# A change to a kernel

A Trainium2 kernel in Tile. Each change is traced through the code before it is run; then its result is given, and at the end why.

## The inputs

From the reference program:

~~~python
D_MODEL = 2048
BATCH = 1
SEQ = 256
DEPTH = 1
DEC_BATCH = 8
DEC_SEQ = 1
PAST_LEN = 2048
PAGE_SIZE = 128
RET_HEADS = 8
RET_QK_DIM = 128
RET_V_DIM = 256
RET_CHUNK = 128
ROPE_BASE = 10000.0
ATT_HEADS = 16
ATT_KV_HEADS = 4
HEAD_DIM = 128
GROUP = ATT_HEADS // ATT_KV_HEADS
IDX_HEADS = 16
IDX_DIM = 64
IDX_W_SCALE = (IDX_HEADS ** -0.5) * (IDX_DIM ** -0.5)
TOPK_MAX = 256
Q_BLOCK = 128
D_FF = 5632
EPS = 1e-6
RET_QK_W = RET_HEADS * RET_QK_DIM
RET_V_W = RET_HEADS * RET_V_DIM
ATT_Q_W = ATT_HEADS * HEAD_DIM
ATT_KV_W = ATT_KV_HEADS * HEAD_DIM
IDX_Q_W = IDX_HEADS * IDX_DIM
SPLITS = (RET_QK_W, RET_QK_W, RET_V_W, RET_V_W,
          ATT_Q_W, ATT_KV_W, ATT_KV_W,
          IDX_Q_W, IDX_DIM, IDX_HEADS,
          D_MODEL, D_MODEL)
IN_W = sum(SPLITS)
kernel_name = "retention_dsa_gated_macaron_step"
_take = jax.vmap(lambda a, i: a[i])
_drawn_inputs = setup_inputs
def setup_inputs(seed: int = 0) -> dict:
    key = jax.random.key(seed)
    ks = jax.random.split(key, 32)
    n_pages = PAST_LEN // PAGE_SIZE
    used = DEC_BATCH * n_pages
    n_phys = used + max(1, used // 4)
    nrm = lambda k, shape, scale: jax.random.normal(k, shape, jnp.float32) * scale
    gain = lambda k, n: 1.0 + 0.02 * jax.random.normal(k, (DEPTH, n), jnp.float32)
    page_table = jax.random.permutation(ks[0], n_phys)[:used].reshape(DEC_BATCH, n_pages).astype(jnp.int32)
    return {
        "x_prompt": nrm(ks[1], (BATCH, SEQ, D_MODEL), 1.0),
        "x_sample": nrm(ks[2], (DEC_BATCH, DEC_SEQ, D_MODEL), 1.0),
        "state_ret": nrm(ks[3], (DEPTH, DEC_BATCH, RET_HEADS, RET_QK_DIM, RET_V_DIM), 0.1),
        "cache_k": nrm(ks[4], (DEPTH, n_phys, PAGE_SIZE, ATT_KV_HEADS, HEAD_DIM), 1.0),
        "cache_v": nrm(ks[5], (DEPTH, n_phys, PAGE_SIZE, ATT_KV_HEADS, HEAD_DIM), 1.0),
        "cache_idx_k": nrm(ks[6], (DEPTH, n_phys, PAGE_SIZE, IDX_DIM), 1.0),
        "page_table": page_table,
        "ffn1_norm": gain(ks[7], D_MODEL),
        "ffn1_w1": nrm(ks[8], (DEPTH, D_MODEL, 2 * D_FF), D_MODEL ** -0.5),
        "ffn1_w2": nrm(ks[9], (DEPTH, D_FF, D_MODEL), D_FF ** -0.5),
        "mix_norm": gain(ks[10], D_MODEL),
        "w_in": nrm(ks[11], (DEPTH, D_MODEL, IN_W), D_MODEL ** -0.5),
        "q_norm": gain(ks[12], HEAD_DIM),
        "k_norm": gain(ks[13], HEAD_DIM),
        "ret_norm": gain(ks[14], RET_V_DIM),
        "w_ret_out": nrm(ks[15], (DEPTH, RET_V_W, D_MODEL), RET_V_W ** -0.5),
        "w_att_out": nrm(ks[16], (DEPTH, ATT_Q_W, D_MODEL), ATT_Q_W ** -0.5),
        "w_o": nrm(ks[17], (DEPTH, D_MODEL, D_MODEL), D_MODEL ** -0.5),
        "ffn2_norm": gain(ks[18], D_MODEL),
        "ffn2_w1": nrm(ks[19], (DEPTH, D_MODEL, 2 * D_FF), D_MODEL ** -0.5),
        "ffn2_w2": nrm(ks[20], (DEPTH, D_FF, D_MODEL), D_FF ** -0.5),
    }
def setup_inputs(seed=0):
    import zlib
    import numpy as np
    out = dict(_drawn_inputs(seed))
    spreads = {}
    factors = {'ffn1_norm': 4.031,
     'q_norm': 54.154,
     'k_norm': 7.496,
     'ret_norm': 40.842,
     'ffn2_norm': 7.493}
    for name, (base, spread) in spreads.items():
        noise = np.random.default_rng([zlib.crc32(name.encode()), seed]).standard_normal(out[name].shape)
        drawn = base * np.exp(spread * noise) if base else spread * noise
        out[name] = __import__('jax').numpy.asarray(drawn.astype(out[name].dtype))
    for name, factor in factors.items():
        out[name] = (out[name] * factor).astype(out[name].dtype)
    return out
~~~

## The kernel

This version passes the check below.

~~~python
from contextlib import ExitStack
import numpy as np
import concourse.bass as bass
import concourse.tile as tile
from concourse import mybir
from concourse._compat import with_exitstack
F32 = mybir.dt.float32
F32R = mybir.dt.float32r
I32 = mybir.dt.int32
U32 = mybir.dt.uint32
AF = mybir.ActivationFunctionType
ALU = mybir.AluOpType
AX = mybir.AxisListType
PSUM = bass.MemoryType.PSUM
DRAM = bass.MemoryType.DRAM
P = 128
D = 2048
KB = D // P
TP = 256
NB = 8
T = TP + NB
FF = 5632
FB = FF // P
CHUNKS = ((0, 16), (16, 32), (32, 44))
EPS = 1e-6
RH = 8
RV = 256
AH = 16
KVH = 4
IH = 16
ID = 64
PAST = 2048
PG = 128
NPG = PAST // PG
NEG = -3.0e38
BIG = -1.0e30
DEC_KEEP = 256
PRO_KEEP = 64
SCALE = float(128 ** -0.5)
OFF = dict(rq=0, rk=1024, rv=2048, rg=4096, aq=6144, ak=8192, av=8704, iq=9216, ik=10240, gr=10320, ga=12368)
ORDER = (("iq", 8), ("ak", 4), ("av", 4), ("aq", 16), ("rk", 8), ("rq", 8), ("rv", 16), ("gr", 16), ("rg", 16),
         ("ga", 16))
NQ = 24
AHEAD = 1500
BEHIND = 200
CC = {}
_c = 0
for _n, _w in (("ident", 128), ("cos", T), ("sin", T), ("causal", 384), ("kdec", 16), ("bm8", 8), ("rep", 128),
               ("pages", 16)):
    CC[_n] = (_c, _c + _w)
    _c += _w
CW = _c
GC = dict(g1=(0, 16), gm=(16, 32), g2=(32, 48), gq=(48, 49), gk=(49, 50), grn=(50, 52))
GW = 52
def log_decay():
    return np.log1p(-np.exp2(-5.0 - np.arange(RH, dtype=np.float32))).astype(np.float32)
def const_table():
    c = np.zeros((P, CW), np.float32)
    def put(n, a):
        s, e = CC[n]
        c[:a.shape[0], s:e] = a
    put("ident", np.eye(P, dtype=np.float32))
    half = 64
    inv = np.power(np.float32(10000.0), -np.arange(half, dtype=np.float32) / np.float32(half)).astype(np.float32)
    pos = np.concatenate([np.arange(TP), np.full(NB, PAST)]).astype(np.float32)
    ang = inv[:, None] * pos[None, :]
    put("cos", np.concatenate([np.cos(ang)] * 2, 0))
    put("sin", np.concatenate([np.sin(ang), -np.sin(ang)], 0))
    t = np.arange(P)
    s0 = np.where(t[None, :] <= t[:, None], 0.0, NEG)
    s1 = np.where(np.arange(TP)[None, :] <= t[:, None] + P, 0.0, NEG)
    put("causal", np.concatenate([s0, s1], 1))
    lg = log_decay()
    j = np.arange(TP, dtype=np.float32)
    kd = np.exp(lg[None, :] * (TP - 1.0 - j)[:, None])
    put("kdec", kd.reshape(2, P, RH).transpose(1, 0, 2).reshape(P, 16))
    bm = np.zeros((P, NB))
    bm[np.arange(P), np.arange(P) // IH] = 1.0 / 32.0
    put("bm8", bm)
    rep = np.zeros((P, P))
    for b in range(NB):
        rep[b, b * AH:(b + 1) * AH] = 1.0
    for h in range(IH):
        rep[64 + h, h::IH] = 1.0
    put("rep", rep)
    put("pages", np.tile(np.arange(16), (P, 1)))
    return c
def decay_table():
    lg = log_decay()
    i = np.arange(TP, dtype=np.float32)
    rel = i[None, :] - np.arange(P, dtype=np.float32)[:, None]
    m = np.where(rel >= 0, np.exp(lg[:, None, None] * np.maximum(rel, 0.0)[None]), 0.0)
    return m.astype(np.float32)
@with_exitstack
def layer(ctx: ExitStack, tc: tile.TileContext, xT, gains, consts, dmat, didx, pt, state, cidx, ck, cv,
          w1a, w2a, wik, win, wro, wao, wo, w1b, w2b,
          yT, o_st, o_k, o_v, o_ik, o_sts):
    nc = tc.nc
    lg = log_decay()
    g1 = [float(np.exp(v)) for v in lg]
    cpool = ctx.enter_context(tc.tile_pool(name="cpool", bufs=1))
    qpool = ctx.enter_context(tc.tile_pool(name="qpool", bufs=NQ))
    rawp = ctx.enter_context(tc.tile_pool(name="rawp", bufs=4))
    hip = ctx.enter_context(tc.tile_pool(name="hip", bufs=3))
    lop = ctx.enter_context(tc.tile_pool(name="lop", bufs=3))
    work = ctx.enter_context(tc.tile_pool(name="work", bufs=2))
    small = ctx.enter_context(tc.tile_pool(name="small", bufs=2))
    psm = ctx.enter_context(tc.tile_pool(name="psm", bufs=3, space=PSUM))
    psa = ctx.enter_context(tc.tile_pool(name="psa", bufs=4, space=PSUM))
    dpool = ctx.enter_context(tc.tile_pool(name="dpool", bufs=1, space=DRAM))
    cnt = [0]
    def nm(s):
        cnt[0] += 1
        return f"{s}_{cnt[0]}"
    def quad(dt=F32, shape=(P, 4, T), s="q"):
        return qpool.tile(list(shape), dt, tag="q", name=nm(s))
    def quads(n, dt=F32, s="q"):
        return [quad(dt, s=s) for _ in range(n)]
    def wt(s="w", shape=(P, T), dt=F32, tag="w", bufs=8):
        return work.tile(list(shape), dt, tag=tag, name=nm(s), bufs=bufs)
    def mt(s, shape=(P, 384), dt=F32):
        return work.tile(list(shape), dt, tag="m", name=nm(s), bufs=9)
    def st(shape, dt=F32, tag="s", bufs=4):
        return small.tile(list(shape), dt, tag=tag, name=nm(tag), bufs=bufs)
    def aux():
        return psa.tile([P, 512], F32, tag="aux", name=nm("aux"))
    class Blocks:
        def __init__(self, n, dt=F32, s="b"):
            self.n, self.dt, self.s, self.t = n, dt, s, {}
        def __getitem__(self, i):
            q = i // 4
            if q not in self.t:
                self.t[q] = quad(self.dt, s=self.s)
            return self.t[q][:, i % 4, :]
    G = cpool.tile([P, GW], F32, name="G")
    nc.scalar.dma_start(G, gains)
    X = Blocks(KB, s="x")
    for q in range(4):
        X[4 * q]
        nc.scalar.dma_start(X.t[q], xT[:, 4 * q:4 * q + 4, :])
    C = cpool.tile([P, CW], F32, name="C")
    nc.scalar.dma_start(C, consts)
    def cc(n):
        if n in GC:
            s, e = GC[n]
            return G[:, s:e]
        s, e = CC[n]
        return C[:, s:e]
    ident = cc("ident")
    onesD = cpool.tile([P, P], F32, name="onesD")
    nc.vector.memset(onesD, 1.0 / D)
    ones128 = cpool.tile([P, P], F32, name="ones128")
    nc.vector.memset(ones128, 1.0 / 128)
    ones256 = cpool.tile([P, P], F32, name="ones256")
    nc.vector.memset(ones256, 1.0 / 256)
    ones1 = cpool.tile([P, P], F32, name="ones1")
    nc.vector.memset(ones1, 1.0)
    epst = cpool.tile([P, 1], F32, name="epst")
    nc.vector.memset(epst, EPS)
    ptb = cpool.tile([P, NB, NPG], I32, name="ptb")
    nc.scalar.dma_start(ptb, bass.AP(tensor=pt.tensor, offset=pt.offset, ap=[[0, P], [NPG, NB], [1, NPG]]))
    ptf = cpool.tile([P, NB, NPG], F32, name="ptf")
    nc.vector.tensor_copy(ptf, ptb)
    did = cpool.tile([P, 1], F32, name="did")
    nc.scalar.dma_start(did, didx)
    kix = cpool.tile([P, 4, NPG], I32, name="kix")
    for s in range(2):
        r = slice(64 * s, 64 * s + 64)
        nc.vector.tensor_scalar(kix[r], ptf[r, s::2, :], 64.0, did[r], op0=ALU.mult, op1=ALU.add)
    xs = dpool.tile([P, KB, T], F32, name="xs")
    gs = dpool.tile([2, KB, P, T], F32, name="gs")
    ats = dpool.tile([P, AH, TP], F32, name="atsd")
    vs = dpool.tile([NB, RH * RV], F32, name="vs")
    def ahead():
        return tc.high_priority(offset=AHEAD)
    lo_turn = [0]
    lo_pool = [0]
    def mblock(src, nk, hi, lo, m=P):
        ps = psm.tile([P, 512], F32, tag="ps", name=nm("ps"))
        for c0 in range(0, nk, 8):
            n = min(8, nk - c0)
            wr = rawp.tile([P, 8, P], F32, tag="wr", name=nm("wr"))
            wh = hip.tile([P, 8, P], F32R, tag="wh", name=nm("wh"))
            wl = lop.tile([P, 8, P], F32R, tag="wl", name=nm("wl"))
            lo_turn[0] += 1
            eng = nc.gpsimd if lo_pool[0] and lo_turn[0] % lo_pool[0] == 0 else nc.vector
            with ahead():
                nc.sync.dma_start(wr[:, :n, :m], src[:, c0:c0 + n, :])
                nc.scalar.activation(wh[:, :n, :m], wr[:, :n, :m], AF.Copy)
                eng.tensor_sub(wl[:, :n, :m], wr[:, :n, :m], wh[:, :n, :m])
            for k in range(n):
                g = c0 + k
                nc.tensor.matmul(ps[:m, :T], wh[:, k, :m], hi[g], start=g == 0, stop=False)
                nc.tensor.matmul(ps[:m, :T], wh[:, k, :m], lo[g], start=False, stop=False)
                nc.tensor.matmul(ps[:m, :T], wl[:, k, :m], hi[g], start=False, stop=g == nk - 1)
        return ps[:m, :T]
    def newton(y, ms, t):
        nc.vector.tensor_tensor(t, y, y, op=ALU.mult)
        nc.vector.scalar_tensor_tensor(t, t, -0.5, ms, op0=ALU.mult, op1=ALU.mult)
        nc.vector.scalar_tensor_tensor(y, t, 1.5, y, op0=ALU.add, op1=ALU.mult)
    def newton_pool(y, ms, t):
        y3 = mt("y3", ms.shape)
        nc.scalar.activation(ms, ms, AF.Copy, scale=-0.5)
        nc.scalar.activation(y3, y, AF.Copy, scale=1.5)
        nc.gpsimd.tensor_mul(t, y, y)
        nc.gpsimd.tensor_mul(t, t, ms)
        nc.gpsimd.tensor_mul(t, t, y)
        nc.gpsimd.tensor_add(y, t, y3)
    def rsqrt(src, y, ms, t):
        nc.vector.tensor_scalar(ms, src, EPS, None, op0=ALU.add)
        nc.scalar.activation(t, ms, AF.Sqrt)
        nc.vector.reciprocal(y, t)
        newton(y, ms, t)
    class Norm:
        def __init__(self, gain):
            self.gain = cc(gain)
            self.hi = Blocks(KB, F32R, "hi")
            self.lo = Blocks(KB, F32R, "lo")
            self.acc = wt("acc", tag="acc", bufs=2)
        def add(self, k, x):
            g = self.gain[:, k:k + 1]
            nc.scalar.activation(self.hi[k], x, AF.Copy, scale=g)
            nc.vector.scalar_tensor_tensor(self.lo[k], x, g, self.hi[k], op0=ALU.mult, op1=ALU.subtract)
        def square(self, k, x):
            if k == 0:
                nc.scalar.activation(self.acc, x, AF.Square)
            else:
                sq = wt("sq")
                nc.scalar.activation(sq, x, AF.Square)
                nc.gpsimd.tensor_add(self.acc, self.acc, sq)
        def done(self):
            ps = aux()
            nc.tensor.matmul(ps[:, :T], onesD, self.acc, start=True, stop=True)
            ms, t = wt("ms"), wt("t")
            self.rstd = wt("rstd", tag="rstd", bufs=2)
            rsqrt(ps[:, :T], self.rstd, ms, t)
            return self.rstd
    def split(v, hi, lo):
        nc.scalar.activation(hi, v, AF.Copy)
        nc.vector.tensor_sub(lo, v, hi)
    def ffn(norm, w1, w2, out):
        for ci, (j0, j1) in enumerate(CHUNKS):
            n = j1 - j0
            hh, hl = Blocks(n, F32R, "hh"), Blocks(n, F32R, "hl")
            for j in range(j0, j1):
                pg = mblock(w1[2 * j], KB, norm.hi, norm.lo)
                if j == 0:
                    rstd = norm.done()
                g = wt("g")
                nc.vector.tensor_mul(g, pg, rstd)
                s = wt("s")
                nc.scalar.activation(s, g, AF.Silu)
                s2 = wt("s2")
                nc.gpsimd.tensor_mul(s2, s, rstd)
                pu = mblock(w1[2 * j + 1], KB, norm.hi, norm.lo)
                h = wt("h")
                nc.vector.tensor_mul(h, pu, s2)
                split(h, hh[j - j0], hl[j - j0])
            for m in range(KB):
                ps = mblock(w2[m][:, j0:j1, :], n, hh, hl)
                out(m, ps, ci == len(CHUNKS) - 1)
    norm = Norm("g1")
    for k in range(KB):
        norm.add(k, X[k])
    for k in range(KB):
        norm.square(k, X[k])
    mixn = Norm("gm")
    def out1(m, ps, last):
        with ahead():
            nc.vector.scalar_tensor_tensor(X[m], ps, 0.5, X[m], op0=ALU.mult, op1=ALU.add)
        if last:
            with ahead():
                mixn.add(m, X[m])
                mixn.square(m, X[m])
            if m % 4 == 3:
                nc.scalar.dma_start(xs[:, m - 3:m + 1, :], X.t[m // 4])
    ffn(norm, w1a, w2a, out1)
    lo_pool[0] = 2
    KT = [[quad(shape=(P, 1024 + h), s="kt") for h in range(2)] for _ in range(4)]
    kt_order = [(p, 8 * h + i) for h in range(2) for p in range(4) for i in range(8)]
    def load_kt(n):
        for _ in range(n):
            p, pg = kt_order.pop(0)
            o = (pg % 8) * PG
            nc.gpsimd.indirect_dma_start(out=KT[p][pg // 8][:, o:o + PG], out_offset=None, in_=cidx,
                                         in_offset=bass.IndirectOffsetOnAxis(ap=kix[:, p, pg:pg + 1], axis=0))
    def mixblock(src, m=P):
        return mblock(src, KB, mixn.hi, mixn.lo, m)
    blocks = {}
    b0 = 0
    for n, c in ORDER:
        for i in range(c):
            blocks[n, i] = win[b0]
            b0 += 1
    ps = mixblock(wik, 80)
    rstd = mixn.done()
    cosr = wt("cosr", tag="cosr", bufs=1)
    sinr = wt("sinr", tag="sinr", bufs=1)
    nc.gpsimd.tensor_mul(cosr, cc("cos"), rstd)
    nc.gpsimd.tensor_mul(sinr, cc("sin"), rstd)
    ik2 = wt("ik2", tag="ik2", bufs=1)
    nc.vector.tensor_mul(ik2[:64], ps[:64], rstd[:64])
    iw = wt("iw", tag="iw", bufs=1)
    nc.vector.tensor_mul(iw[64:80], ps[64:80], rstd[64:80])
    nc.scalar.activation(ik2[64:], ik2[:64], AF.Copy)
    nc.scalar.dma_start(o_ik, ik2[:64])
    IQ = Blocks(8, s="iq")
    for i in range(8):
        ps = mixblock(blocks["iq", i])
        nc.vector.tensor_mul(IQ[i], ps, rstd)
        load_kt(8)
    tasks, slow = [], []
    owed = [0.0, 0.0]
    def run_one(q):
        while q:
            try:
                with tc.high_priority(offset=-BEHIND):
                    next(q[0])
                return
            except StopIteration:
                q.pop(0)
    def step(n=1.0, m=0.0):
        for i, (q, r) in enumerate(((tasks, n), (slow, m))):
            owed[i] += r
            while owed[i] >= 1.0:
                owed[i] -= 1.0
                run_one(q)
    def drain(q):
        while q:
            run_one(q)
    pbias = wt("pbias", shape=(P, 384), tag="pbias", bufs=1)
    def prompt_index():
        pw = aux()
        wtok = st([P, 2, IH], tag="wtok", bufs=1)
        for tt in range(2):
            nc.tensor.transpose(pw[:, IH * tt:IH * tt + IH], iw[64:80, P * tt:P * tt + P], ident[64:80, 64:80])
        nc.vector.tensor_scalar(wtok.rearrange("p a b -> p (a b)"), pw[:, :2 * IH], 1.0 / 32.0, None, op0=ALU.mult)
        sc = mt("isc")
        cur = cc("causal")
        for h in range(IH):
            r = slice(64 * (h % 2), 64 * (h % 2) + 64)
            pi = aux()
            for tt, c0, n in ((0, 0, 128), (1, 128, 256)):
                nc.tensor.matmul(pi[:, c0:c0 + n], IQ[h // 2][r, P * tt:P * tt + P], ik2[r, :n], start=True, stop=True)
            rl = mt("rl")
            nc.scalar.activation(rl, pi[:, :384], AF.Relu)
            for tt, c0, n in ((0, 0, 128), (1, 128, 256)):
                nc.vector.scalar_tensor_tensor(sc[:, c0:c0 + n], rl[:, c0:c0 + n], wtok[:, tt, h:h + 1],
                                               cur[:, c0:c0 + n], op0=ALU.mult, op1=ALU.add)
            cur = sc
            yield
        wk = mt("iwk")
        for tt, c0, n in ((0, 0, 128), (1, 128, 256)):
            src = sc
            for r in range(PRO_KEEP // 8):
                m8 = st([P, 8], tag="m8")
                nc.vector.max(m8, src[:, c0:c0 + n])
                nc.vector.match_replace(out=wk[:, c0:c0 + n], in_to_replace=m8, in_values=src[:, c0:c0 + n],
                                        imm_value=NEG)
                src = wk
                if r % 4 == 3:
                    yield
        nc.vector.tensor_tensor(pbias, wk, sc, op=ALU.is_equal)
        nc.vector.tensor_scalar(pbias, pbias, NEG, None, op0=ALU.mult)
        yield
    dec = {}
    def decode_index():
        for p in range(4):
            for s in range(2):
                r = slice(64 * s, 64 * s + 64)
                nc.vector.tensor_copy(KT[p][1][r, 1024:1025], ik2[r, TP + 2 * p + s:TP + 2 * p + s + 1])
        qs = st([P, NB, IH], tag="qs", bufs=1)
        nc.vector.memset(qs, 0.0)
        for s in range(2):
            for par in range(2):
                for hq in range(2):
                    IQ[4 * hq]
                    src = IQ.t[hq][64 * par:64 * par + 64, :, TP + s::2].rearrange("p h b -> p b h")
                    nc.vector.tensor_copy(qs[64 * s:64 * s + 64, s::2, 8 * hq + par:8 * hq + 8:2], src)
        qz = st([P, 4, NB, IH], tag="qz", bufs=1)
        nc.vector.memset(qz, 0.0)
        for p in range(4):
            nc.vector.tensor_copy(qz[:, p, 2 * p:2 * p + 2, :], qs[:, 2 * p:2 * p + 2, :])
        pw = aux()
        nc.tensor.matmul(pw[:, :NB], cc("rep")[64:80], iw[64:80, TP:], start=True, stop=True)
        w8 = st([P, NB], tag="w8", bufs=1)
        nc.vector.tensor_mul(w8, pw[:, :NB], cc("bm8"))
        S8 = wt("S8", shape=(NB, PAST + 1), tag="S8", bufs=1)
        yield
        for c0, n in ((0, 512), (512, 512), (1024, 512), (1536, 513)):
            pi = aux()
            for a, w in (((0, min(n, 512)), (512, 1)) if n > 512 else ((0, n),)):
                if a == 512:
                    pi = aux()
                half, o = (0, c0) if c0 < 1024 else (1, c0 - 1024)
                for p in range(4):
                    nc.tensor.matmul(pi[:, :w], qz[:, p].rearrange("p b h -> p (b h)"),
                                     KT[p][half][:, o + a:o + a + w], start=p == 0, stop=p == 3)
                rl = mt("drl", (P, 512))
                nc.scalar.activation(rl[:, :w], pi[:, :w], AF.Relu)
                p8 = aux()
                nc.tensor.matmul(p8[:NB, :w], w8, rl[:, :w], start=True, stop=True)
                nc.scalar.activation(S8[:, c0 + a:c0 + a + w], p8[:NB, :w], AF.Copy)
                yield
        iu = st([NB, DEC_KEEP], U32, tag="iu", bufs=1)
        for r in range(DEC_KEEP // 8):
            m8 = st([NB, 8], tag="m88")
            nc.vector.max(m8, S8)
            nc.vector.max_index(iu[:, 8 * r:8 * r + 8], m8, S8)
            if r < DEC_KEEP // 8 - 1:
                nc.vector.match_replace(out=S8, in_to_replace=m8, in_values=S8, imm_value=NEG)
            yield
        uf = st([NB, DEC_KEEP], tag="uf", bufs=1)
        nc.vector.tensor_copy(uf, iu)
        b8 = st([NB, DEC_KEEP + 1], tag="b8", bufs=1)
        nc.vector.tensor_scalar(b8[:, :DEC_KEEP], uf, PAST - 0.5, BIG, op0=ALU.is_ge, op1=ALU.mult)
        mx = st([NB, 1], tag="mx8")
        nc.vector.tensor_reduce(mx, uf, axis=AX.X, op=ALU.max)
        nc.vector.tensor_scalar(b8[:, DEC_KEEP:], mx, PAST - 0.5, BIG, op0=ALU.is_lt, op1=ALU.mult)
        pb = aux()
        nc.tensor.matmul(pb[:, :DEC_KEEP + 1], cc("rep")[:NB], b8, start=True, stop=True)
        dbias = wt("dbias", tag="dbias", bufs=1)[:, :DEC_KEEP + 1]
        nc.scalar.activation(dbias, pb[:, :DEC_KEEP + 1], AF.Copy)
        pi = aux()
        for tt in range(2):
            nc.tensor.transpose(pi[:, NB * tt:NB * tt + NB], uf[:, P * tt:P * tt + P], ident[:NB, :NB])
        idc = st([P, 16], tag="idc", bufs=1)
        nc.vector.tensor_scalar(idc, pi[:, :16], PAST - 1.0, None, op0=ALU.min)
        ii = st([P, 16], I32, tag="ii", bufs=1)
        nc.vector.tensor_copy(ii, idc)
        nc.vector.tensor_single_scalar(ii, ii, 7, op=ALU.arith_shift_right)
        pgf = st([P, 16], tag="pgf", bufs=1)
        nc.vector.tensor_copy(pgf, ii)
        oh = st([P, 16, NPG], tag="oh", bufs=1)
        nc.vector.tensor_tensor(oh, cc("pages")[:, None, :].to_broadcast([P, 16, NPG]),
                                pgf[:, :, None].to_broadcast([P, 16, NPG]), op=ALU.is_equal)
        for tt in range(2):
            nc.vector.tensor_mul(oh[:, NB * tt:NB * tt + NB], oh[:, NB * tt:NB * tt + NB], ptf)
        ph = st([P, 16], tag="ph", bufs=1)
        nc.vector.tensor_reduce(ph, oh, axis=AX.X, op=ALU.add)
        nc.vector.tensor_sub(ph, ph, pgf)
        rowi = st([P, 16], I32, tag="rowi", bufs=1)
        nc.vector.scalar_tensor_tensor(rowi, ph, float(PG), idc, op0=ALU.mult, op1=ALU.add)
        dec.update(rowi=rowi, dbias=dbias)
        yield
    KN = Blocks(KVH, s="kn")
    VN = quad(shape=(P, 2, 512), s="vn")
    QN = Blocks(AH, s="qn")
    ATS = st([P, AH, NB], tag="ats", bufs=1)
    QS = st([P, AH, NB], tag="qsmp", bufs=1)
    KS = st([P, KVH, NB], tag="ksmp", bufs=1)
    VSELF = st([P, KVH, NB], tag="vself", bufs=1)
    def qknorm(raw, gain, mul):
        for i in (0, 2):
            ss, y, t = (mt(n, (P, 2, T)) for n in ("ss", "y", "t"))
            for j in range(2):
                sq = wt("sq")
                nc.scalar.activation(sq, raw[:, i + j, :], AF.Square)
                pq = aux()
                nc.tensor.matmul(pq[:, :T], ones128, sq, start=True, stop=True)
                nc.scalar.activation(ss[:, j, :], pq[:, :T], AF.Identity, bias=epst)
            nc.scalar.activation(t, ss, AF.Sqrt)
            nc.vector.reciprocal(y, t)
            newton_pool(y, ss, t)
            r = raw[:, i:i + 2, :]
            nc.vector.scalar_tensor_tensor(r, r, gain, y, op0=ALU.mult, op1=ALU.mult)
            if mul is not None:
                nc.vector.tensor_scalar(r, r, mul, None, op0=ALU.mult)
    def k_task():
        qknorm(KN.t[0], cc("gk"), None)
        nc.scalar.dma_start(o_k, KN.t[0])
        nc.vector.tensor_copy(KS, KN.t[0][:, :, TP:])
        yield
    def v_task(VT):
        nc.scalar.dma_start(o_v, VT)
        nc.vector.tensor_copy(VSELF, VT[:, :, TP:])
        for tt in range(2):
            pv = aux()
            for i in range(4):
                nc.tensor.transpose(pv[:, P * i:P * i + P], VT[:, i, P * tt:P * tt + P], ident)
            nc.scalar.activation(VN[:, tt, :], pv, AF.Copy)
        yield
    def q_task(g):
        qknorm(QN.t[g], cc("gq"), SCALE)
        nc.vector.tensor_copy(QS[:, 4 * g:4 * g + 4, :], QN.t[g][:, :, TP:])
        yield
    def prompt_attention(g):
        kn = KN[g]
        sm = {}
        mx = st([P, 8], tag="pmx")
        for i in range(4):
            h = 4 * g + i
            pa = aux()
            for tt, c0, n in ((0, 0, 128), (1, 128, 256)):
                nc.tensor.matmul(pa[:, c0:c0 + n], QN[h][:, P * tt:P * tt + P], kn[:, :n], start=True, stop=True)
            s = mt("psc")
            nc.vector.tensor_add(s, pa[:, :384], pbias)
            for tt, c0, n in ((0, 0, 128), (1, 128, 256)):
                nc.vector.tensor_reduce(mx[:, 2 * i + tt:2 * i + tt + 1], s[:, c0:c0 + n], axis=AX.X, op=ALU.max)
            sm[i] = s
            yield
        nm8 = st([P, 8], tag="pnm")
        nc.vector.tensor_scalar(nm8, mx, -1.0, None, op0=ALU.mult)
        sums = st([P, 8], tag="psum8")
        for i in range(4):
            for tt, c0, n in ((0, 0, 128), (1, 128, 256)):
                c = 2 * i + tt
                nc.scalar.activation(sm[i][:, c0:c0 + n], sm[i][:, c0:c0 + n], AF.Exp, bias=nm8[:, c:c + 1],
                                     accum_out=sums[:, c:c + 1])
        rc = st([P, 8], tag="prc")
        nc.vector.reciprocal(rc, sums)
        yield
        for i in range(4):
            h = 4 * g + i
            pp = sm[i]
            for tt, c0, n in ((0, 0, 128), (1, 128, 256)):
                c = 2 * i + tt
                nc.vector.tensor_scalar(pp[:, c0:c0 + n], pp[:, c0:c0 + n], rc[:, c:c + 1], None, op0=ALU.mult)
            pT = aux()
            for a in range(3):
                nc.tensor.transpose(pT[:, P * a:P * a + P], pp[:, P * a:P * a + P], ident)
            pts = mt("pts")
            nc.scalar.activation(pts, pT[:, :384], AF.Copy)
            po = aux()
            vsl = slice(P * g, P * g + P)
            nc.tensor.matmul(po[:, :P], VN[:, 0, vsl], pts[:, :P], start=True, stop=True)
            nc.tensor.matmul(po[:, P:TP], VN[:, 0, vsl], pts[:, P:2 * P], start=True, stop=False)
            nc.tensor.matmul(po[:, P:TP], VN[:, 1, vsl], pts[:, 2 * P:], start=False, stop=True)
            at = wt("att")
            nc.scalar.activation(at[:, :TP], po[:, :TP], AF.Copy)
            nc.scalar.dma_start(ats[:, h, :], at[:, :TP])
            yield
    def gather(src, b, s):
        t = quad(shape=(P, 2, 512), s=s)
        for tt in range(2):
            c = NB * tt + b
            nc.gpsimd.indirect_dma_start(out=t[:, tt, :], out_offset=None, in_=src,
                                         in_offset=bass.IndirectOffsetOnAxis(ap=dec["rowi"][:, c:c + 1], axis=0))
        return t
    def decode_attention():
        sT = psa.tile([P, 512], F32, tag="sT", name=nm("sT"), bufs=1)
        own = st([P, NB, KVH, 4], tag="own", bufs=1)
        for g in range(KVH):
            nc.vector.tensor_mul(own[:, :, g, :].rearrange("p b i -> p i b"), QS[:, 4 * g:4 * g + 4, :],
                                 KS[:, g:g + 1, :].to_broadcast([P, 4, NB]))
        yield
        for b in range(NB):
            kb = gather(ck, b, "kb")
            for tt in range(2):
                pk = aux()
                for g in range(KVH):
                    nc.tensor.transpose(pk[:, P * g:P * g + P], kb[:, tt, P * g:P * g + P], ident)
                kt = mt("dkt", (P, 512))
                nc.scalar.activation(kt, pk, AF.Copy)
                for g in range(KVH):
                    o = 128 * tt + 16 * b + 4 * g
                    nc.tensor.matmul(sT[:, o:o + 4], kt[:, P * g:P * g + P], QS[:, 4 * g:4 * g + 4, b],
                                     start=True, stop=True)
            yield
        sTs = mt("sTs", (P, TP))
        nc.scalar.activation(sTs, sT[:, :TP], AF.Copy)
        pd = aux()
        for tt in range(2):
            nc.tensor.transpose(pd[:, P * tt:P * tt + P], sTs[:, P * tt:P * tt + P], ident)
        nc.tensor.matmul(pd[:, TP:TP + 1], own.rearrange("p b g i -> p (b g i)"), ones1[:, :1], start=True, stop=True)
        sd = mt("sd", (P, DEC_KEEP + 1))
        nc.vector.tensor_add(sd, pd[:, :DEC_KEEP + 1], dec["dbias"])
        mx = st([P, 1], tag="dmx")
        nc.vector.tensor_reduce(mx, sd, axis=AX.X, op=ALU.max)
        nc.vector.tensor_scalar(mx, mx, -1.0, None, op0=ALU.mult)
        sm = st([P, 1], tag="dsm")
        nc.scalar.activation(sd, sd, AF.Exp, bias=mx, accum_out=sm)
        rc = st([P, 1], tag="drc")
        nc.vector.reciprocal(rc, sm)
        nc.vector.tensor_scalar(sd, sd, rc, None, op0=ALU.mult)
        pp = aux()
        for tt in range(2):
            nc.tensor.transpose(pp[:, P * tt:P * tt + P], sd[:, P * tt:P * tt + P], ident)
        pts = mt("dpt", (P, TP))
        nc.scalar.activation(pts, pp[:, :TP], AF.Copy)
        dg = mt("dg", (P, P))
        nc.vector.tensor_scalar(dg, ident, sd[:, DEC_KEEP:], None, op0=ALU.mult)
        pw = aux()
        nc.tensor.matmul(pw[:, :P], ones1, dg, start=True, stop=True)
        ow = mt("ow", (P, NB, KVH, 4))
        pw4 = pw[:, :P].rearrange("p (b g i) -> p b g i", b=NB, g=KVH)
        for g in range(KVH):
            nc.vector.tensor_mul(ow[:, :, g, :], pw4[:, :, g, :], VSELF[:, g, :, None].to_broadcast([P, NB, 4]))
        yield
        oT = psa.tile([P, 512], F32, tag="sT", name=nm("oT"), bufs=1)
        for b in range(NB):
            vb = gather(cv, b, "vb")
            for g in range(KVH):
                o = 16 * b + 4 * g
                for tt in range(2):
                    nc.tensor.matmul(oT[:, o:o + 4], vb[:, tt, P * g:P * g + P],
                                     pts[:, P * tt + o:P * tt + o + 4], start=tt == 0, stop=tt == 1)
            yield
        oT4 = oT[:, :P].rearrange("p (b g i) -> p g i b", b=NB, g=KVH)
        for g in range(KVH):
            nc.vector.tensor_add(ATS[:, 4 * g:4 * g + 4, :], oT4[:, g], ow[:, :, g, :].rearrange("p b i -> p i b"))
        yield
    tasks.append(prompt_index())
    slow.append(decode_index())
    for i in range(4):
        ps = mixblock(blocks["ak", i])
        nc.vector.tensor_mul(KN[i], ps, rstd)
        step(1, 1.5)
    tasks.insert(0, k_task())
    VT = quad(s="vt")
    for i in range(4):
        ps = mixblock(blocks["av", i])
        nc.vector.tensor_mul(VT[:, i, :], ps, rstd)
        step(2, 0.5)
    tasks.insert(0, v_task(VT))
    for i in range(AH):
        ps = mixblock(blocks["aq", i])
        nc.vector.tensor_mul(QN[i], ps, rstd)
        if i % 4 == 3:
            tasks.insert(0, q_task(i // 4))
        step(1.5, 0.5)
    drain(tasks)
    for g in range(KVH):
        tasks.append(prompt_attention(g))
    RK = Blocks(RH, s="rk")
    RQ = Blocks(RH, s="rq")
    def rotary(ps, out, mul):
        a, b = wt("ra"), wt("rb")
        nc.vector.scalar_tensor_tensor(a, ps, mul, cosr, op0=ALU.mult, op1=ALU.mult)
        nc.vector.scalar_tensor_tensor(b[:64], ps[64:], mul, sinr[64:], op0=ALU.mult, op1=ALU.mult)
        nc.vector.scalar_tensor_tensor(b[64:], ps[:64], mul, sinr[:64], op0=ALU.mult, op1=ALU.mult)
        nc.gpsimd.tensor_add(out, a, b)
    for i in range(RH):
        ps = mixblock(blocks["rk", i])
        rotary(ps, RK[i], SCALE)
        step(1, 0.5)
    for i in range(RH):
        ps = mixblock(blocks["rq", i])
        rotary(ps, RQ[i], 1.0)
        step(1, 0.5)
    VR = [quad(shape=(P, 2, 512), s="vr") for _ in range(4)]
    for i in range(16):
        ps = mixblock(blocks["rv", i])
        v = wt("rv")
        nc.vector.tensor_mul(v, ps, rstd)
        pv = aux()
        for tt in range(2):
            nc.tensor.transpose(pv[:, P * tt:P * tt + P], v[:, P * tt:P * tt + P], ident)
        nc.tensor.transpose(pv[:NB, TP:TP + P], v[:, TP:], ident)
        nc.scalar.activation(VR[i // 4][:, :, P * (i % 4):P * (i % 4) + P],
                             pv[:, :TP].rearrange("p (a b) -> p a b", a=2), AF.Copy)
        if i % 4 == 0:
            v8 = mt("v8", (NB, 512))
        nc.scalar.activation(v8[:, P * (i % 4):P * (i % 4) + P], pv[:NB, TP:TP + P], AF.Copy)
        if i % 4 == 3:
            nc.scalar.dma_start(vs[:, 512 * (i // 4):512 * (i // 4) + 512], v8)
        step(1.5, 0.5)
    drain(tasks)
    slow.append(decode_attention())
    RO = Blocks(16, s="ro")
    def retention_decode():
        po = psa.tile([P, RH, 2, NB], F32, tag="sT", name=nm("pod"), bufs=1)
        for b in range(NB):
            for hf in range(2):
                sb = quad(shape=(P, 4, RV), s="sb")
                nc.scalar.dma_start(sb, state[b, 4 * hf:4 * hf + 4].rearrange("h d e -> d h e"))
                vb = quad(shape=(P, 4, RV), s="vbc")
                nc.scalar.dma_start(vb.rearrange("p h e -> p (h e)"),
                                    vs[b:b + 1, 1024 * hf:1024 * hf + 1024].to_broadcast([P, 1024]))
                for i in range(4):
                    h = 4 * hf + i
                    kv = mt("kv", (P, RV))
                    nc.scalar.activation(kv, vb[:, i, :], AF.Copy, scale=RK[h][:, TP + b:TP + b + 1])
                    nc.vector.scalar_tensor_tensor(sb[:, i, :], sb[:, i, :], g1[h], kv, op0=ALU.mult, op1=ALU.add)
                    for e in range(2):
                        nc.tensor.matmul(po[:, h, e, b:b + 1], sb[:, i, P * e:P * e + P],
                                         RQ[h][:, TP + b:TP + b + 1], start=True, stop=True)
                nc.scalar.dma_start(o_sts[b, 4 * hf:4 * hf + 4].rearrange("h d e -> d h e"), sb)
                yield
        for h in range(RH):
            for e in range(2):
                nc.vector.tensor_copy(RO[2 * h + e][:, TP:], po[:, h, e, :])
        yield
    def retention_prompt():
        for h in range(RH):
            dm = mt("dm", (P, TP))
            nc.scalar.dma_start(dm, dmat[h])
            k, q = RK[h], RQ[h]
            v = VR[h // 2]
            o = RV * (h % 2)
            pk = aux()
            for tt in range(2):
                nc.tensor.transpose(pk[:, P * tt:P * tt + P], k[:, P * tt:P * tt + P], ident)
            kd = mt("kd", (P, TP))
            kdec = cc("kdec")
            for tt in range(2):
                nc.scalar.activation(kd[:, P * tt:P * tt + P], pk[:, P * tt:P * tt + P], AF.Copy,
                                     scale=kdec[:, 8 * tt + h:8 * tt + h + 1])
            p_s = aux()
            nc.tensor.matmul(p_s[:, :TP], k[:, :P], q[:, :TP], start=True, stop=True)
            nc.tensor.matmul(p_s[:, TP:TP + P], k[:, P:TP], q[:, P:TP], start=True, stop=True)
            ss = mt("rs")
            nc.vector.tensor_mul(ss[:, :TP], p_s[:, :TP], dm)
            nc.vector.tensor_mul(ss[:, TP:], p_s[:, TP:384], dm[:, :P])
            yield
            for e in range(2):
                po = aux()
                vo = slice(o + P * e, o + P * e + P)
                nc.tensor.matmul(po[:, :TP], v[:, 0, vo], ss[:, :TP], start=True, stop=False)
                nc.tensor.matmul(po[:, P:TP], v[:, 1, vo], ss[:, TP:], start=False, stop=True)
                nc.scalar.activation(RO[2 * h + e][:, :TP], po[:, :TP], AF.Copy)
            pst = aux()
            for tt in range(2):
                nc.tensor.matmul(pst[:, :RV], kd[:, P * tt:P * tt + P], v[:, tt, o:o + RV], start=tt == 0,
                                 stop=tt == 1)
            so = mt("so", (P, RV))
            nc.vector.tensor_copy(so, pst[:, :RV])
            nc.scalar.dma_start(o_st[h], so)
            yield
    def group_norm():
        for hq in range(4):
            ss, y, t = (mt(n, (P, 2, T)) for n in ("ss", "y", "t"))
            for i in range(2):
                h = 2 * hq + i
                pq = aux()
                for e in range(2):
                    sq = wt("sq")
                    nc.scalar.activation(sq, RO[2 * h + e], AF.Square)
                    nc.tensor.matmul(pq[:, :T], ones256, sq, start=e == 0, stop=e == 1)
                nc.scalar.activation(ss[:, i, :], pq[:, :T], AF.Identity, bias=epst)
            nc.scalar.activation(t, ss, AF.Sqrt)
            nc.vector.reciprocal(y, t)
            newton_pool(y, ss, t)
            for i in range(2):
                h = 2 * hq + i
                for e in range(2):
                    nc.vector.scalar_tensor_tensor(RO[2 * h + e], RO[2 * h + e], cc("grn")[:, e:e + 1], y[:, i, :],
                                                   op0=ALU.mult, op1=ALU.mult)
            yield
    tasks += [retention_prompt(), retention_decode(), group_norm()]
    def gate(i, n, which):
        ps = mixblock(blocks[n, i])
        g = wt("g")
        nc.vector.tensor_mul(g, ps, rstd)
        s = wt("s")
        nc.scalar.activation(s, g, AF.Sigmoid)
        nc.scalar.dma_start(gs[which, i], s)
    for i in range(16):
        gate(i, "gr", 0)
        step(2.5, 0.5)
    drain(tasks)
    RHI, RLO = Blocks(16, F32R, "rhi"), Blocks(16, F32R, "rlo")
    for i in range(16):
        ps = mixblock(blocks["rg", i])
        g = wt("g")
        nc.vector.tensor_mul(g, ps, rstd)
        s = wt("s")
        nc.scalar.activation(s, g, AF.Silu)
        r = wt("r")
        nc.gpsimd.tensor_mul(r, s, RO[i])
        split(r, RHI[i], RLO[i])
        step(0, 1.0)
    for i in range(16):
        gate(i, "ga", 1)
        step(0, 1.0)
    drain(slow)
    MG = Blocks(16, s="mg")
    AHI, ALO = Blocks(16, F32R, "ahi"), Blocks(16, F32R, "alo")
    MHI, MLO = Blocks(16, F32R, "mhi"), Blocks(16, F32R, "mlo")
    def sgate(which, i):
        t = wt("sg", tag="sg", bufs=3)
        nc.scalar.dma_start(t, gs[which, i])
        return t
    ATT = Blocks(16, s="att")
    for q in range(4):
        ATT[4 * q]
        nc.scalar.dma_start(ATT.t[q][:, :, :TP], ats[:, 4 * q:4 * q + 4, :])
        nc.gpsimd.tensor_copy(ATT.t[q][:, :, TP:], ATS[:, 4 * q:4 * q + 4, :])
    for m in range(KB):
        ps = mblock(wro[m], 16, RHI, RLO)
        nc.vector.tensor_mul(MG[m], ps, sgate(0, m))
        split(ATT[m], AHI[m], ALO[m])
    for m in range(KB):
        ps = mblock(wao[m], 16, AHI, ALO)
        t = wt("at")
        nc.vector.tensor_mul(t, ps, sgate(1, m))
        t2 = wt("at2")
        nc.gpsimd.tensor_add(t2, t, MG[m])
        split(t2, MHI[m], MLO[m])
    lo_pool[0] = 0
    X = Blocks(KB, s="x")
    for q in range(4):
        X[4 * q]
        nc.scalar.dma_start(X.t[q], xs[:, 4 * q:4 * q + 4, :])
    norm = Norm("g2")
    for m in range(KB):
        ps = mblock(wo[m], 16, MHI, MLO)
        nc.vector.tensor_add(X[m], ps, X[m])
        with ahead():
            norm.add(m, X[m])
            norm.square(m, X[m])
    def out2(m, ps, last):
        nc.vector.scalar_tensor_tensor(X[m], ps, 0.5, X[m], op0=ALU.mult, op1=ALU.add)
        if last:
            nc.scalar.dma_start(yT[:, m, :], X[m])
    ffn(norm, w1b, w2b, out2)
_OUTS = (((P, KB, T), "o_y"), ((RH, P, RV), "o_st"), ((P, KVH, T), "o_k"), ((P, KVH, T), "o_v"), ((ID, T), "o_ik"),
         ((NB, RH, P, RV), "o_sts"))
def _blocks(w):
    k, m = w.shape
    return np.ascontiguousarray(w.reshape(k // P, P, m // P, P).transpose(2, 1, 0, 3))
def _layout(inp):
    a = {n: np.asarray(v) for n, v in inp.items()}
    x = np.concatenate([a["x_prompt"][0], a["x_sample"][:, 0]], 0)
    r = {"xT": np.ascontiguousarray(x.reshape(T, KB, P).transpose(2, 1, 0))}
    c = np.zeros((P, GW), np.float32)
    for n, key, w in (("g1", "ffn1_norm", 16), ("gm", "mix_norm", 16), ("g2", "ffn2_norm", 16), ("gq", "q_norm", 1),
                      ("gk", "k_norm", 1), ("grn", "ret_norm", 2)):
        s, e = GC[n]
        c[:, s:e] = a[key][0].reshape(w, P).T
    r["gains"] = c
    r["consts"] = const_table()
    r["dmat"] = decay_table()
    r["didx"] = (np.arange(P) % 64).astype(np.float32)[:, None]
    r["pt"] = a["page_table"]
    r["state"] = a["state_ret"][0]
    r["cidx"] = np.ascontiguousarray(a["cache_idx_k"][0].transpose(0, 2, 1)).reshape(-1, PG)
    r["ck"] = a["cache_k"][0].reshape(-1, KVH * P)
    r["cv"] = a["cache_v"][0].reshape(-1, KVH * P)
    def w1(w):
        return np.ascontiguousarray(w.reshape(KB, P, 2, FB, P).transpose(3, 2, 1, 0, 4)).reshape(2 * FB, P, KB, P)
    r["w1a"] = w1(a["ffn1_w1"][0])
    r["w2a"] = _blocks(a["ffn1_w2"][0])
    w = a["w_in"][0]
    r["wik"] = np.ascontiguousarray(w[:, OFF["ik"]:OFF["ik"] + 80].reshape(KB, P, 80).transpose(1, 0, 2))
    r["win"] = np.concatenate([_blocks(w[:, OFF[n]:OFF[n] + P * k]) for n, k in ORDER], 0)
    r["wro"] = _blocks(a["w_ret_out"][0])
    r["wao"] = _blocks(a["w_att_out"][0])
    r["wo"] = _blocks(a["w_o"][0])
    r["w1b"] = w1(a["ffn2_w1"][0])
    r["w2b"] = _blocks(a["ffn2_w2"][0])
    return r
def kernel(**inputs):
    import concourse.bacc as bacc
    from concourse.bass_utils import run_bass_kernel_spmd
    arrays = {n: np.ascontiguousarray(v) for n, v in _layout(inputs).items()}
    nc = bacc.Bacc("TRN2", target_bir_lowering=False, num_devices=1)
    args = [nc.dram_tensor(n, v.shape, mybir.dt.from_np(v.dtype), kind="ExternalInput").ap()
            for n, v in arrays.items()]
    args += [nc.dram_tensor(n, s, F32, kind="ExternalOutput").ap() for s, n in _OUTS]
    with tile.TileContext(nc, schedule_with_timeline_sim=True) as tc:
        layer(tc, *args)
    o = run_bass_kernel_spmd(nc, [arrays], core_ids=[0]).results[0]
    y = o["o_y"].transpose(2, 1, 0).reshape(T, D)
    k = o["o_k"].transpose(2, 1, 0)
    v = o["o_v"].transpose(2, 1, 0)
    ik = o["o_ik"].T
    f = np.ascontiguousarray
    return (f(y[None, :TP]), f(y[TP:, None]), o["o_st"][None, None], f(k[None, None, :TP]), f(v[None, None, :TP]),
            f(ik[None, None, :TP]), o["o_sts"][None], f(k[None, TP:, None]), f(v[None, TP:, None]),
            f(ik[None, TP:, None]))
~~~

## The check

Each version is built for the chip and then run in the instruction-level simulator with its race detector on. The run must end, and the outputs must be finite and agree with the reference within bounds. A version can fail by a data race, a semaphore race, a deadlock, NaN or inf, wrong values, a read of memory that it has not written, or a refusal by the build. The simulator fills memory that was never written with NaN and refuses most reads of bytes that still belong to an earlier tile. Tile gives a tile its slot at its first write; tiles of one tag take their slots in the order in which the code first writes them, while other ready work may be reordered; a deadlock over slots is found when the kernel is built.

## Change 1, to the kernel above

~~~diff
--- before.py
+++ after.py
@@ -38,11 +38,11 @@
 PRO_KEEP = 64
 SCALE = float(128 ** -0.5)
 OFF = dict(rq=0, rk=1024, rv=2048, rg=4096, aq=6144, ak=8192, av=8704, iq=9216, ik=10240, gr=10320, ga=12368)
-ORDER = (("iq", 8), ("ak", 4), ("av", 4), ("aq", 16), ("rk", 8), ("rq", 8), ("rv", 16), ("gr", 16), ("rg", 16),
-         ("ga", 16))
+ORDER = (("iq", 8), ("ak", 4), ("av", 4), ("aq", 16), ("rk", 8), ("rq", 8), ("rv", 16), ("gr", 16), ("ga", 16),
+         ("rg", 16))
 NQ = 24
 AHEAD = 1500
-BEHIND = 200
+BEHIND = 60
 CC = {}
 _c = 0
 for _n, _w in (("ident", 128), ("cos", T), ("sin", T), ("causal", 384), ("kdec", 16), ("bm8", 8), ("rep", 128),
@@ -106,8 +106,9 @@
     work = ctx.enter_context(tc.tile_pool(name="work", bufs=2))
     small = ctx.enter_context(tc.tile_pool(name="small", bufs=2))
     psm = ctx.enter_context(tc.tile_pool(name="psm", bufs=3, space=PSUM))
-    psa = ctx.enter_context(tc.tile_pool(name="psa", bufs=4, space=PSUM))
+    psa = ctx.enter_context(tc.tile_pool(name="psa", bufs=3, space=PSUM))
     dpool = ctx.enter_context(tc.tile_pool(name="dpool", bufs=1, space=DRAM))
+    print("free", tile.free_sbuf_bytes_per_partition(tc))
     cnt = [0]
     def nm(s):
         cnt[0] += 1
@@ -124,6 +125,8 @@
         return small.tile(list(shape), dt, tag=tag, name=nm(tag), bufs=bufs)
     def aux():
         return psa.tile([P, 512], F32, tag="aux", name=nm("aux"))
+    def auxm():
+        return psa.tile([P, 512], F32, tag="auxm", name=nm("auxm"), bufs=1)
     class Blocks:
         def __init__(self, n, dt=F32, s="b"):
             self.n, self.dt, self.s, self.t = n, dt, s, {}
@@ -174,7 +177,7 @@
     def ahead():
         return tc.high_priority(offset=AHEAD)
     lo_turn = [0]
-    lo_pool = [0]
+    lo_pool = [()]
     def mblock(src, nk, hi, lo, m=P):
         ps = psm.tile([P, 512], F32, tag="ps", name=nm("ps"))
         for c0 in range(0, nk, 8):
@@ -183,7 +186,7 @@
             wh = hip.tile([P, 8, P], F32R, tag="wh", name=nm("wh"))
             wl = lop.tile([P, 8, P], F32R, tag="wl", name=nm("wl"))
             lo_turn[0] += 1
-            eng = nc.gpsimd if lo_pool[0] and lo_turn[0] % lo_pool[0] == 0 else nc.vector
+            eng = nc.gpsimd if lo_turn[0] % 4 in lo_pool[0] else nc.vector
             with ahead():
                 nc.sync.dma_start(wr[:, :n, :m], src[:, c0:c0 + n, :])
                 nc.scalar.activation(wh[:, :n, :m], wr[:, :n, :m], AF.Copy)
@@ -194,6 +197,9 @@
                 nc.tensor.matmul(ps[:m, :T], wh[:, k, :m], lo[g], start=False, stop=False)
                 nc.tensor.matmul(ps[:m, :T], wl[:, k, :m], hi[g], start=False, stop=g == nk - 1)
         return ps[:m, :T]
+    def root(ms, y, t):
+        nc.scalar.activation(t, ms, AF.Ln)
+        nc.scalar.activation(y, t, AF.Exp, scale=-0.5)
     def newton(y, ms, t):
         nc.vector.tensor_tensor(t, y, y, op=ALU.mult)
         nc.vector.scalar_tensor_tensor(t, t, -0.5, ms, op0=ALU.mult, op1=ALU.mult)
@@ -208,8 +214,7 @@
         nc.gpsimd.tensor_add(y, t, y3)
     def rsqrt(src, y, ms, t):
         nc.vector.tensor_scalar(ms, src, EPS, None, op0=ALU.add)
-        nc.scalar.activation(t, ms, AF.Sqrt)
-        nc.vector.reciprocal(y, t)
+        root(ms, y, t)
         newton(y, ms, t)
     class Norm:
         def __init__(self, gain):
@@ -229,7 +234,7 @@
                 nc.scalar.activation(sq, x, AF.Square)
                 nc.gpsimd.tensor_add(self.acc, self.acc, sq)
         def done(self):
-            ps = aux()
+            ps = auxm()
             nc.tensor.matmul(ps[:, :T], onesD, self.acc, start=True, stop=True)
             ms, t = wt("ms"), wt("t")
             self.rstd = wt("rstd", tag="rstd", bufs=2)
@@ -275,7 +280,6 @@
             if m % 4 == 3:
                 nc.scalar.dma_start(xs[:, m - 3:m + 1, :], X.t[m // 4])
     ffn(norm, w1a, w2a, out1)
-    lo_pool[0] = 2
     KT = [[quad(shape=(P, 1024 + h), s="kt") for h in range(2)] for _ in range(4)]
     kt_order = [(p, 8 * h + i) for h in range(2) for p in range(4) for i in range(8)]
     def load_kt(n):
@@ -308,13 +312,13 @@
     for i in range(8):
         ps = mixblock(blocks["iq", i])
         nc.vector.tensor_mul(IQ[i], ps, rstd)
-        load_kt(8)
+        load_kt(5)
     tasks, slow = [], []
     owed = [0.0, 0.0]
     def run_one(q):
         while q:
             try:
-                with tc.high_priority(offset=-BEHIND):
+                with tc.high_priority(offset=-BEHIND if q is tasks else -6 * BEHIND):
                     next(q[0])
                 return
             except StopIteration:
@@ -443,6 +447,8 @@
         nc.vector.scalar_tensor_tensor(rowi, ph, float(PG), idc, op0=ALU.mult, op1=ALU.add)
         dec.update(rowi=rowi, dbias=dbias)
         yield
+    gqs = st([P, 1], tag="gqs", bufs=1)
+    nc.vector.tensor_scalar(gqs, cc("gq"), SCALE, None, op0=ALU.mult)
     KN = Blocks(KVH, s="kn")
     VN = quad(shape=(P, 2, 512), s="vn")
     QN = Blocks(AH, s="qn")
@@ -450,7 +456,7 @@
     QS = st([P, AH, NB], tag="qsmp", bufs=1)
     KS = st([P, KVH, NB], tag="ksmp", bufs=1)
     VSELF = st([P, KVH, NB], tag="vself", bufs=1)
-    def qknorm(raw, gain, mul):
+    def qknorm(raw, gain):
         for i in (0, 2):
             ss, y, t = (mt(n, (P, 2, T)) for n in ("ss", "y", "t"))
             for j in range(2):
@@ -459,15 +465,12 @@
                 pq = aux()
                 nc.tensor.matmul(pq[:, :T], ones128, sq, start=True, stop=True)
                 nc.scalar.activation(ss[:, j, :], pq[:, :T], AF.Identity, bias=epst)
-            nc.scalar.activation(t, ss, AF.Sqrt)
-            nc.vector.reciprocal(y, t)
+            root(ss, y, t)
             newton_pool(y, ss, t)
             r = raw[:, i:i + 2, :]
             nc.vector.scalar_tensor_tensor(r, r, gain, y, op0=ALU.mult, op1=ALU.mult)
-            if mul is not None:
-                nc.vector.tensor_scalar(r, r, mul, None, op0=ALU.mult)
     def k_task():
-        qknorm(KN.t[0], cc("gk"), None)
+        qknorm(KN.t[0], cc("gk"))
         nc.scalar.dma_start(o_k, KN.t[0])
         nc.vector.tensor_copy(KS, KN.t[0][:, :, TP:])
         yield
@@ -481,7 +484,7 @@
             nc.scalar.activation(VN[:, tt, :], pv, AF.Copy)
         yield
     def q_task(g):
-        qknorm(QN.t[g], cc("gq"), SCALE)
+        qknorm(QN.t[g], gqs)
         nc.vector.tensor_copy(QS[:, 4 * g:4 * g + 4, :], QN.t[g][:, :, TP:])
         yield
     def prompt_attention(g):
@@ -605,13 +608,15 @@
     for i in range(4):
         ps = mixblock(blocks["ak", i])
         nc.vector.tensor_mul(KN[i], ps, rstd)
-        step(1, 1.5)
+        load_kt(6)
+        step(2, 1.0)
+    lo_pool[0] = (0, 1, 2)
     tasks.insert(0, k_task())
     VT = quad(s="vt")
     for i in range(4):
         ps = mixblock(blocks["av", i])
         nc.vector.tensor_mul(VT[:, i, :], ps, rstd)
-        step(2, 0.5)
+        step(3, 0.5)
     tasks.insert(0, v_task(VT))
     for i in range(AH):
         ps = mixblock(blocks["aq", i])
@@ -643,7 +648,7 @@
         ps = mixblock(blocks["rv", i])
         v = wt("rv")
         nc.vector.tensor_mul(v, ps, rstd)
-        pv = aux()
+        pv = auxm()
         for tt in range(2):
             nc.tensor.transpose(pv[:, P * tt:P * tt + P], v[:, P * tt:P * tt + P], ident)
         nc.tensor.transpose(pv[:NB, TP:TP + P], v[:, TP:], ident)
@@ -657,9 +662,10 @@
         step(1.5, 0.5)
     drain(tasks)
     slow.append(decode_attention())
+    lo_pool[0] = (0, 2)
     RO = Blocks(16, s="ro")
     def retention_decode():
-        po = psa.tile([P, RH, 2, NB], F32, tag="sT", name=nm("pod"), bufs=1)
+        po = auxm()[:, :P].rearrange("p (h e b) -> p h e b", h=RH, e=2)
         for b in range(NB):
             for hf in range(2):
                 sb = quad(shape=(P, 4, RV), s="sb")
@@ -728,8 +734,7 @@
                     nc.scalar.activation(sq, RO[2 * h + e], AF.Square)
                     nc.tensor.matmul(pq[:, :T], ones256, sq, start=e == 0, stop=e == 1)
                 nc.scalar.activation(ss[:, i, :], pq[:, :T], AF.Identity, bias=epst)
-            nc.scalar.activation(t, ss, AF.Sqrt)
-            nc.vector.reciprocal(y, t)
+            root(ss, y, t)
             newton_pool(y, ss, t)
             for i in range(2):
                 h = 2 * hq + i
@@ -747,7 +752,10 @@
         nc.scalar.dma_start(gs[which, i], s)
     for i in range(16):
         gate(i, "gr", 0)
-        step(2.5, 0.5)
+        step(1.2, 0.5)
+    for i in range(16):
+        gate(i, "ga", 1)
+        step(1.2, 1.0)
     drain(tasks)
     RHI, RLO = Blocks(16, F32R, "rhi"), Blocks(16, F32R, "rlo")
     for i in range(16):
@@ -759,10 +767,7 @@
         r = wt("r")
         nc.gpsimd.tensor_mul(r, s, RO[i])
         split(r, RHI[i], RLO[i])
-        step(0, 1.0)
-    for i in range(16):
-        gate(i, "ga", 1)
-        step(0, 1.0)
+        step(0, 1.5)
     drain(slow)
     MG = Blocks(16, s="mg")
     AHI, ALO = Blocks(16, F32R, "ahi"), Blocks(16, F32R, "alo")
@@ -787,7 +792,7 @@
         t2 = wt("at2")
         nc.gpsimd.tensor_add(t2, t, MG[m])
         split(t2, MHI[m], MLO[m])
-    lo_pool[0] = 0
+    lo_pool[0] = ()
     X = Blocks(KB, s="x")
     for q in range(4):
         X[4 * q]
~~~

### Trace

1. The hunks in order.
- `ORDER` swaps `rg` and `ga`; `BEHIND` goes from 200 to 60.
- `psa` goes from 4 buffers to 3; a `print` calls `tile.free_sbuf_bytes_per_partition(tc)`.
- `auxm()` is a new PSUM tag with one buffer.
- `lo_pool` becomes a tuple tested by `lo_turn[0] % 4 in lo_pool[0]`.
- `root` (Ln, then Exp) replaces Sqrt plus reciprocal in `rsqrt`, `qknorm` and `group_norm`.
- `Norm.done` and the `rv` transposes use `auxm`; retention's `po` moves from tag `sT` to `auxm`.
- `load_kt(8)` becomes `load_kt(5)`, with `load_kt(6)` in the `ak` loop; `slow` runs at `-6 * BEHIND`.
- `gqs` holds q gain times SCALE; `qknorm` loses `mul`.
- Step rates change in `ak`, `av`, `gr` and `rg`; the `ga` loop moves before `rg`.

2. Weight order. Does block indexing still match the packed weights? `r["win"]` concatenates over `ORDER`, and `blocks[n, i] = win[b0]` walks the same `ORDER`. Each name keeps its own block, so this closes.

3. PSUM banks. `psm` has 3, `aux` 3, `sT` 1, `auxm` 1: 8 banks of 2 KiB, which is all PSUM has per partition. The total was 3 + 4 + 1 before. The `print` is a Python call on the builder with no instruction in it; its definition is not printed, so whether that name exists stays a small open risk.

4. Can three `aux` slots stall? The code-order maximum counts. In `decode_index` a chunk holds `pi`, then `p8` after the Relu has read `pi`: at most 2. In the last chunk (513) the width-1 part takes a fresh `pi` after the first was read. `prompt_attention` reads `pT` into `pts` before `po`. `retention_prompt` reads `pk` before `p_s`, and each `po` before the next. No `aux` tile is live across a `yield`. Each tag is first written in code order, so the oldest unissued instruction always has a slot. Closed.

5. Can the single `auxm` slot stall or be overwritten? Its tiles in code order are `done` of g1, `done` of mixn, sixteen `pv` in `rv`, `po` in `retention_decode`, and `done` of g2. Each `pv` is read by the `VR` and `v8` copies before the next trip. `po` lives across yields, but the `gr` and `ga` gates take no `auxm`. Its last reads are `nc.vector.tensor_copy(RO[2 * h + e][:, TP:], po[:, h, e, :])`, and `drain(tasks)` puts them ahead of g2. Closed.

6. Contents of the new `po`. `auxm()[:, :P].rearrange("p (h e b) -> p h e b", h=RH, e=2)` gives 8·2·8 = 128 columns, as the old tile shape did. Each column is one `start=True, stop=True` matmul. The Trainium skill's PSUM page says a first matmul clears only the bank's written bits, not its data, so earlier columns survive. All b, h, e are written before the final copies. Closed.

7. `KT` loading, the riskiest change. The `iq` loop loads 8·5 = 40 pages, then `ak` loads 6 per trip: 46, 52, 58, 64. `kt_order` has 64 entries, so `pop(0)` never empties early. It lists half 0 (32 entries), then half 1.

8. Does a score read come before its page? In `ak`, `load_kt(6)` stands before `step(2, 1.0)`, one slow part per trip.
- Trip 0: set-up, which writes column 1024 of the half-1 tiles.
- Trip 1: `c0 = 0`, half 0, all 32 pages already issued.
- Trip 2: `c0 = 512`, half 0.
- Trip 3: `c0 = 1024`, half 1, with 64 of 64 issued in this same trip.
The two parts of the last chunk run in `av`, where 4·0.5 = 2 parts. Every read follows its write in code, so Tile orders them. `owed` adds exact 1.0 and 0.5 values, so no part slips earlier.

9. Set-up at trip 0 first-writes `KT[2][1]` and `KT[3][1]` by `tensor_copy(KT[p][1][r, 1024:1025], ...)` at low priority, and later DMAs write columns 0 to 1023. Could the DMA land in another tile's bytes? The slot comes with the first write and the columns are disjoint; the copy needs `ik2` and a free slot, in its turn behind the earlier first writes of its tag. Both exist, so neither write depends on a later one. Closed as far as the printed lines show.

10. The 24 `q` slots. In `av`: mixn hi/lo 8, KT 8, IQ 2, KN 1, VT 1 = 20. QN follows in `aq`; by then all six KT-reading parts are issued, 4 in `ak` and 2 in `av`, so KT releases precede the second QN tile in code. In `gr`: mixn 8, RK 2, RQ 2, VR 4, RO 4 = 20, plus `sb` and `vbc` = 22. `ga` adds one `kb`, which reaches 23 at worst. In `rg`: mixn 8, RO 4, RHI/RLO 8, one gather = 21. All are within 24.

11. The 9 `m` slots. In `av`, at most: `isc`, `iwk`, one `rl`, one `drl`, and `ss`, `y`, `t`, `y3` = 8. In `gr`: `kd`, `rs`, `dm` and the one being formed, fewer. In `ga` with `decode_attention`: `pts` and `ow` cross yields, beside at most four from `group_norm`: 6, plus a transient. Closed.

12. Order of `dec`. `decode_index` has 1 + 5 + 32 + 1 = 39 parts. Slow trips by the end of `rv` are 4 + 2 + 8 + 4 + 4 + 8 = 30, `gr` adds 8, and the first `ga` trip runs the 39th, which sets `dec`. `decode_attention` then starts behind it in the list, so `dec["rowi"]` exists. `drain(slow)` still precedes the reads of `ATS`.

13. `rg` reads `RO`. Tasks number 16 + 17 + 4 = 37; 32 trips at 1.2 give about 38, and `drain(tasks)` stands before the `rg` loop anyway. `sT` now serves only `sT` and `oT`, and `sTs` reads the first before `oT` is written. `gs[1]` is written in `ga`, ahead of `sgate(1, m)`. Closed.

14. Values of `root`. It forms exp(−0.5·ln(ms)) = ms^−0.5. The input is a mean square plus 1e-6, so Ln gets a positive number. The Trainium skill's ScalarE page measures Exp off by up to 165 ULP, about 2e-5; a Newton step turns error e into about 1.5e², below fp32 rounding. `newton_pool` scales `ms` only after `root` has read it, and `t` is rewritten after its use. Could `rstd` rounding flip a top-k choice? Only near-ties at the fp32 rounding level could move. A small risk remains.

15. `gqs` is [P, 1] fp32, written from `cc("gq")` and SCALE before any `q_task`. r·gain·SCALE·y equals the old product to rounding. Keys use `cc("gk")` unscaled as before. Closed.

16. `lo_pool`. The empty tuple makes `in` false, so VectorE is used. (0, 1, 2) and (0, 2) send `tensor_sub` to GpSimd with SBUF operands `wr`, `wh`, `wl`. PSUM, which GpSimd cannot touch, is not involved. The final assignment is `()`, not 0, so `in` stays legal.

17. Weighing. No certain fault was found. The riskiest new access is the half-1 `KT` read in `ak` trip 3, closed by `load_kt(6)` standing before `step(2, 1.0)` with 40 + 24 = 64. What remains is the unseen `free_sbuf_bytes_per_partition` and near-tie selection. The forecast is that the version passes.

Verdict before the run: it passes the check (chance of passing: 85 in 100).

### Result

The version passed the check.

## Why change 1 passed

A near version deadlocked:

~~~text
DeadlockException: Deadlock detected!
Tile sg_2849_19124 (needed by I-19125, InstDMACopy from kernel.py::777) is waiting for a slot of tag 'sg' of pool 'work' (bufs=3); all of that tag's slots are held by sg_2823_18924, sg_2833_18992, sg_2841_19058.
Tile sT_2349_16002 (needed by I-16113, InstMatmult from kernel.py::560) is waiting for a slot of tag 'sT' of pool 'psa' (bufs=1); all of that tag's slots are held by pod_2278_15645.
[cut]
~~~

From that version to this one:

~~~diff
--- before.py
+++ after.py
@@ -666,5 +666,5 @@
     RO = Blocks(16, s="ro")
     def retention_decode():
-        po = psa.tile([P, RH, 2, NB], F32, tag="sT", name=nm("pod"), bufs=1)
+        po = auxm()[:, :P].rearrange("p (h e b) -> p h e b", h=RH, e=2)
         for b in range(NB):
             for hf in range(2):
~~~

The fragile place is the overlap of two long-lived PSUM tiles. By recount, `retention_decode` runs from about `gr` trip 15 to `ga` trip 12, counting trips from 1, and its `po` stays live throughout. `decode_attention` starts in `ga` trip 2 and first writes its `sT` tile in trip 3. Passing code puts `po` in `auxm`, whose next user is `norm.done()` of `g2`, after `drain(tasks)`. So `sT` has its one slot free.

The near version kept `po` in `tag="sT"` with `bufs=1`. The message says `sT_2349_16002`, needed by `InstMatmult` I-16113, waits on a slot held by `pod_2278_15645`. Likely closing of the cycle: each gather makes two `dkt` tiles that only that matmul frees. Sixteen exceed the nine `m` slots, so the later `kv` tiles that `po` needs get no slot. The `sg` wait is likely downstream; the message is cut.

The starting kernel also had `po` on `sT`. There 32 slow parts preceded `gr`, and `gr` added 8. Only the 40th, the set-up without an `sT` matmul, entered `decode_attention`, and the task parts had ended a trip earlier. The rule is from the stated slot order and the code: with a one-slot tag, the second of two interleaved tiles waits for the first one's release, and the build deadlocks when that release needs something that the waiting work holds.

On a chip. No chip run of this version is shown, and a pass in the simulator leaves that open.

The trace in hindsight. The forecast was right. Steps 5 and 13 decided it: step 5 gives `auxm` no user between `po`'s first write and last read, and step 13 notes that `sT` serves only `sT` and `oT`. Neither says that `po` on `sT` would overlap `decode_attention` in the new `ga` loop, so the move's purpose was missed, and step 17 ranked the `KT` read as riskiest. No step's conclusion is false, but some details are. Step 1 leaves `ga` out of the changed step rates, although it goes from `step(0, 1.0)` to `step(1.2, 1.0)`, which is what lets `retention_decode` run beside `decode_attention`. Step 10 calls six parts KT-reading, but the set-up only writes `KT` and five parts read it. Step 12 says 30 slow trips where it counts parts. Step 14 counts the error of Exp but not that of Ln. The recounts of 64 pages, 39 parts, 37 task parts and 8 banks hold. The run settles that `free_sbuf_bytes_per_partition` exists and that near-tie selection stayed within bounds on the checked inputs. Step 3 left the `print` call open because its definition is not printed.

To carry over. When step rates or loops are moved so that two generators interleave, check for each one-buffer tag they share that one tile's last read comes, in code order, before the next tile's first write.
